# A change to a kernel

A Trainium2 kernel in raw Bass for eight cores. Each change is traced through the code before it is run; then its result is given, and at the end why.

## The inputs

From the reference program:

~~~python
D_MODEL = 1024
BATCH = 4
SEQ = 4096
DEPTH = 2
DEC_BATCH = 128
DEC_SEQ = 8
PAST_LEN = 8192
PAGE_SIZE = 128
N_HEADS = 16
N_KV_HEADS = 2
HEAD_DIM = 64
GROUP = N_HEADS // N_KV_HEADS
ATTN_WIDTH = N_HEADS * HEAD_DIM
KV_WIDTH = N_KV_HEADS * HEAD_DIM
CONV_DIM = D_MODEL
CONV_GROUPS = 16
CONV_WIDTH = 3
WINDOW = 128
BLOCK = 128
N_BUCKETS = 32
MAX_DISTANCE = 128
D_FF = 4 * D_MODEL
N_BRANCH = 2
N_MOD = 6
RMS_EPS = 1e-6
NEG_INF = -1e30
PROJ_COLS = 3 * CONV_DIM + ATTN_WIDTH + 2 * KV_WIDTH + N_BRANCH * D_MODEL
SPLITS = (CONV_DIM, 2 * CONV_DIM, 3 * CONV_DIM, 3 * CONV_DIM + ATTN_WIDTH,
          3 * CONV_DIM + ATTN_WIDTH + KV_WIDTH, 3 * CONV_DIM + ATTN_WIDTH + 2 * KV_WIDTH)
kernel_name = "hybrid_conv_swa_sink_decoder_step"
def setup_inputs(seed: int = 0) -> dict:
    key = jax.random.key(seed)
    ks = jax.random.split(key, 26)
    def nrm(k, shape, scale):
        return jax.random.normal(k, shape, jnp.float32) * scale
    buf = min(WINDOW, PAST_LEN)
    return {
        "x_prompt": nrm(ks[0], (BATCH, SEQ, D_MODEL), 1.0),
        "x_sample": nrm(ks[1], (DEC_BATCH, DEC_SEQ, D_MODEL), 1.0),
        "c_prompt": nrm(ks[2], (BATCH, D_MODEL), 1.0),
        "c_sample": nrm(ks[3], (DEC_BATCH, D_MODEL), 1.0),
        "state_conv": nrm(ks[4], (DEPTH, DEC_BATCH, CONV_WIDTH - 1, CONV_DIM), 1.0),
        "cache_k": nrm(ks[5], (DEPTH, DEC_BATCH, buf, N_KV_HEADS, HEAD_DIM), 1.0),
        "cache_v": nrm(ks[6], (DEPTH, DEC_BATCH, buf, N_KV_HEADS, HEAD_DIM), 1.0),
        "w_ada": nrm(ks[7], (DEPTH, D_MODEL, N_MOD * D_MODEL), 0.3 * D_MODEL ** -0.5),
        "b_ada": nrm(ks[8], (DEPTH, N_MOD * D_MODEL), 0.02),
        "g_pre1": 1.0 + nrm(ks[9], (DEPTH, D_MODEL), 0.05),
        "w_in": nrm(ks[10], (DEPTH, D_MODEL, PROJ_COLS), D_MODEL ** -0.5),
        "conv_w": nrm(ks[11], (DEPTH, CONV_WIDTH, CONV_DIM), CONV_WIDTH ** -0.5),
        "w_br_conv": nrm(ks[12], (DEPTH, CONV_DIM, D_MODEL), CONV_DIM ** -0.5),
        "w_br_attn": nrm(ks[13], (DEPTH, ATTN_WIDTH, D_MODEL), ATTN_WIDTH ** -0.5),
        "w_o": nrm(ks[14], (DEPTH, D_MODEL, D_MODEL), D_MODEL ** -0.5),
        "sinks": nrm(ks[15], (DEPTH, N_HEADS), 0.5),
        "g_post1": 1.0 + nrm(ks[16], (DEPTH, D_MODEL), 0.05),
        "g_pre2": 1.0 + nrm(ks[17], (DEPTH, D_MODEL), 0.05),
        "w_ff1": nrm(ks[18], (DEPTH, D_MODEL, D_FF), D_MODEL ** -0.5),
        "w_ff2": nrm(ks[19], (DEPTH, D_FF, D_MODEL), D_FF ** -0.5),
        "g_post2": 1.0 + nrm(ks[20], (DEPTH, D_MODEL), 0.05),
        "rel_table": nrm(ks[21], (N_BUCKETS, N_HEADS), 0.5),
    }
~~~

## The kernel

This version passes the check below. Parts that the changes do not touch are left out, as marked.

~~~python
import math
from contextlib import ExitStack
import numpy as np
import concourse.bass as bass
import concourse.mybir as mybir
from concourse.bass_utils import run_bass_kernel_spmd
F32 = mybir.dt.float32
BF16 = mybir.dt.bfloat16
AF = mybir.ActivationFunctionType
ALU = mybir.AluOpType
NCORES = 8
D = 1024
NCH = 8
DEPTH = 2
NPB = 18
NSEQ = 16
PROJ = 6400
DFF = 4096
EPS = 1e-6
WCOLS = 256
def _rel_bucket_np(dist):
    n = np.maximum(dist, 0)
    max_exact = 16
    nf = np.maximum(n, 1).astype(np.float32)
    large = max_exact + (np.log(nf / np.float32(max_exact)) / np.float32(math.log(128 / max_exact))
                         * np.float32(32 - max_exact)).astype(np.int32)
    large = np.minimum(large, 31)
    return np.where(n < max_exact, n, large)
def _frev():
    f = np.zeros((33, 383), np.float32)
    for y in range(383):
        dist = 255 - y
        if 0 <= dist < 128:
            f[int(_rel_bucket_np(np.array(dist))), y] = 1.0
        else:
            f[32, y] = 1.0
    return f
# ... lines 38 to 52 left out
def _attn_row_perm():
    rows = []
    for c in range(8):
        rows += list(range(c * 64, (c + 1) * 64))
        rows += list(range((8 + c) * 64, (9 + c) * 64))
    return np.array(rows)
class Signal:
    def __init__(self, sem, name, step, counted):
        self.sem, self.name, self.step = sem, name, step
        self.counted = counted
        self.n = 0
        self.at = {}
    def done(self, ins, *keys):
        ins.then_inc(self.sem, self.step)
        self.n += self.step
        for key in keys:
            assert key not in self.at, (self.name, key)
            self.at[key] = self.n
class Engine:
    def __init__(self, e):
        self.e = e
        self.passed = {}
    def wait_ge(self, sig, *key):
        if sig.counted is None:
            return
        v = sig.counted[key]
        if v > self.passed.get(sig.name, 0):
            self.passed[sig.name] = v
            self.e.wait_ge(sig.sem, v)
T = 384
NTILE = 6
NWSLOT = 11
PER_PASS = 69
W_CG, W_KV, W_Q, W_GATE, W_BG, W_BRC, W_BRA, W_WO, W_FF1, W_FF2 = 0, 8, 9, 13, 21, 25, 29, 33, 37, 53
PARTS = {"sc1": (0, 8, 0, "a"), "sh1": (1, 0, None, "b"), "ga1": (2, 16, 8, "g"),
         "sc2": (3, 32, 16, "a"), "sh2": (4, 24, None, "b"), "ga2": (5, 40, 24, "g")}
MODS = {(0, 1): (0, "ga1"), (0, 2): (0, "sc2"), (0, 3): (0, "sh2"), (0, 4): (0, "ga2"),
# ... lines 90 to 92 left out
    def __init__(self, t):
        self.t, self.group, self.side = t, t // 2, t % 2
        self.has_s = t == NTILE - 1
        self.Tp = 256 if self.has_s else 384
        self.slot = 1 + 3 * self.side
    def lo(self, l):
        return 128 if self.t == 0 and l == 1 else 0
    def ulo(self, l):
        return max(0, self.lo(l) - 2)
    def is_s(self, j):
        return self.has_s and j == 2
    def units(self, l):
        return [(j, quad) for j in range(self.lo(l) // 128, 3) for quad in range(2)]
TL = [Tile(t) for t in range(NTILE)]
def slice_of(kind, m):
    if kind in ("cg", "xc"):
        return W_CG + m, 0 if kind == "cg" else 1
    if kind in ("k", "v"):
        return W_KV, 0 if kind == "k" else 1
    first = {"q": W_Q, "gate": W_GATE, "bg": W_BG, "brc": W_BRC, "bra": W_BRA, "wo": W_WO, "ff1": W_FF1}[kind]
    return first + m // 2, m % 2
def following(t, l):
    if l + 1 < DEPTH:
        return t, l + 1
    return (t + 2, 0) if t + 2 < NTILE else None
def norm_chain(t, l, which, at):
    out = [(at["rms"], ("stat", which, t, l, 7)), (at["rms"], ("rms", which, t, l))]
    nxt = (t, l) if which == "post1" else following(t, l)
    pre = "pre2" if which == "post1" else "pre1"
    for c in range(0, NCH, 2):
        out.append((at["res"][c + 1], ("res", which, t, l, c)))
        if nxt and c > 0:
            out.append((at["res"][c + 1], ("sq", pre) + nxt + (c - 2,)))
    if nxt:
        out.append((at["res"][7], ("sq", pre) + nxt + (6,)))
        out.append((at["pre"], ("rms", pre) + nxt))
        for c in range(0, NCH, 2):
            out.append((at["nrm"][c], ("nrm", pre) + nxt + (c,)))
    return out
AT_WO = {"rms": 1, "res": (3, 3, 5, 5, 7, 7, 9, 9), "pre": 14, "nrm": (15, 15, 16, 16, 17, 17, 18, 18)}
AT_FF1 = {"rms": 1, "res": (3, 3, 4, 4, 6, 6, 8, 8), "pre": 12, "nrm": (12, 12, 13, 13, 15, 15, 17, 17)}
AT_FF2 = {"rms": 1, "res": (1, 1, 3, 3, 5, 5, 7, 7), "pre": 11, "nrm": (11, 11, 11, 11, 13, 13, 13, 13)}
AT_GATE = {"rms": 1, "res": (3, 3, 5, 5, 6, 6, 8, 8), "pre": 12, "nrm": (12, 12, 13, 13, 15, 15, 16, 16)}
def woven(units, extras):
    out, extras = [], list(extras)
    for end, steps in units:
        out += steps
        while extras and extras[0][0] <= end:
            out.append(extras.pop(0)[1])
    return out + [s for _, s in extras]
def dense_block(t, l, kinds, first=0):
    return [(first + i, [("dense", t, l, kind, m)]) for i, (kind, m) in enumerate(kinds)]
def head_block(t, l, kinds, first=0):
    four = tuple(kinds[:4])
    return [(first + 1, [("four", t, l, four, 0)]), (first + 3, [("four", t, l, four, 1)])] + dense_block(t, l, kinds[4:], first + 4)
def pair(t, l, kind, m):
    return [("four", t, l, ((kind, m), (kind, m + 1)), part) for part in range(2)]
def ff2_block(t, l, ms, first=0):
    out = []
    for i, m in enumerate(ms):
        out.append((first + 4 * i + 1, [("ff2", t, l, m, 0)] + ([("stat", "post2", t, l, m - 1)] if m else [])))
        out.append((first + 4 * i + 3, [("ff2", t, l, m, 1)]))
    return out
def conv_block(t, l):
    out = [("dense", t, l, "bg", 0)]
    for m in range(1, NCH):
        out += [("dense", t, l, "bg", m), ("conv", t, l, m - 1)]
    return out + [("conv", t, l, 7)] + pair(t, l, "brc", 0) + [("dense", t, l, "brc", m) for m in range(2, NCH)]
def attention_events(a, b, l):
    units = [(t, l, n) for t in (a, b) for n in range(len(TL[t].units(l)))]
    def score(u, kb):
        return [("sc",) + u + (kb,), ("ex",) + u + (kb,), ("pr",) + u + (kb,)]
    events = [score(units[0], 0), score(units[0], 1)]
    for i, u in enumerate(units):
        more = i + 1 < len(units)
        events.append(score(units[i + 1], 0) if more else [])
        events.append([("wd",) + u] + (score(units[i + 1], 1)[:1] if more else []) + [("fd",) + u] + (score(units[i + 1], 1)[1:] if more else []) + [("fo",) + u])
    return events
def with_attention(work, events):
    cost = [{"conv": 3, "mod": 10, "carry": 0}.get(s[0], 8) for s in work]
    out, done, total, late = [], 0, sum(cost), []
    i = 0
    for s, w in zip(work, cost):
        out.append(s)
        out += late
        late = []
        done += w
        while i < len(events) and done * len(events) >= (i + 0.5) * total:
            out += events[i][:-1]
            late += events[i][-1:]
            i += 1
    return out + late + [x for e in events[i:] for x in e]
def make_plan():
    plan = [("sq", "pre1", 0, 0, c) for c in range(0, NCH, 2)] + [("rms", "pre1", 0, 0)]
    plan += [("mod", 0, "sc1"), ("mod", 0, "sh1")]
    plan += [("nrm", "pre1", 0, 0, c) for c in range(0, NCH, 2)]
    first_b = [(9 + c // 2, ("sq", "pre1", 1, 0, c)) for c in range(0, NCH, 2)] + [(13, ("rms", "pre1", 1, 0))]
    first_b += [(14 + c // 2, ("nrm", "pre1", 1, 0, c)) for c in range(0, NCH, 2)]
    first_b.insert(6, (15, ("h_norm",)))
    cgxc = [(kind, m) for m in range(NCH) for kind in ("cg", "xc")]
    ff1 = [("ff1", m) for m in range(32)]
    for group in range(NTILE // 2):
        for l in range(DEPTH):
            a, b = 2 * group, 2 * group + 1
            def mods(n):
                return [("mod",) + MODS[l, n]] if group == 0 and (l, n) in MODS else []
            last = (group - 1, 1) if l == 0 else (group, 0)
            for t in (a, b):
                p = head_block(t, l, [("q", m) for m in range(6)])
                kv = [("dense", t, l, "k", 0), ("v", t, l)]
                if TL[t].has_s:
                    kv += [("kvout", l, 1), ("kvout", l, 2)]
                p += [(7, kv + ([("diag", group, l)] if t == b else []))] + dense_block(t, l, [("gate", m) for m in range(12)], 8)
                extras = []
                if t == 1 and l == 0:
                    extras = [(1, ("h_aff",)), (5, ("h_kv",))]
                if t == a:
                    extras = first_b if last[0] < 0 else norm_chain(2 * last[0] + 1, last[1], "post2", AT_GATE)
                plan += woven(p, extras)
            plan += mods(1)
            plan += [("dense", a, l, "q", m) for m in (6, 7)]
            work = [("dense", a, l) + s for s in cgxc] + ([("h_u",)] if a == 0 and l == 0 else []) + [("carry", a, l)]
            work += [("dense", b, l, "q", m) for m in (6, 7)] + [("dense", b, l) + s for s in cgxc] + [("carry", b, l)]
            work += mods(2) + conv_block(a, l) + conv_block(b, l) + mods(3)
            plan += with_attention(work, attention_events(a, b, l)) + [("kvcopy", group, l)]
            for t in (a, b):
                order = [("bra", m) for m in range(4)]
                for m in range(4, NCH):
                    order += [("gate", m + 8), ("bra", m)]
                p = dense_block(t, l, order)
                wo = [(13, pair(t, l, "wo", 0))]
                for m in range(2, NCH):
                    wo.append((12 + m, [("dense", t, l, "wo", m)] + ([("stat", "post1", t, l, m - 2)])))
# ... lines 226 to 243 left out
PLAN = make_plan()
def weight_order():
    out, seen = [], set()
    def use(key):
        if key not in seen:
            seen.add(key)
            out.append(key)
# ... lines 251 to 262 left out
WORDER = weight_order()
WINDEX = {key: k for k, key in enumerate(WORDER)}
def emit(nc, counts):
    def din(name, shape):
        return nc.dram_tensor(name, list(shape), F32, kind="ExternalInput").ap()
    def dout(name, shape):
        return nc.dram_tensor(name, list(shape), F32, kind="ExternalOutput").ap()
# ... lines 270 to 280 left out
    sconv = din("sconv", [DEPTH, 128, NCH * 32])
# ... lines 282 to 293 left out
    def sb(name, shape, dt):
        return es.enter_context(nc.sbuf_tensor(name, list(shape), dt))
    signals = {}
    def signal(name, step=1):
        s = Signal(es.enter_context(nc.semaphore(name)), name, step, None if counts is None else counts[name])
        signals[name] = s
        return s
# ... lines 301 to 312 left out
    PT = att[:, 2048:4096].bitcast(BF16).rearrange("p (u k g c q) -> p u k g c q", u=2, k=2, g=2, c=4)
# ... lines 314 to 328 left out
    hh = bflat[:, 5120:6144].rearrange("p (c t) -> p c t", c=NCH)
# ... lines 330 to 335 left out
    diag = sb("diag", [128, 24, 128], BF16)
# ... lines 337 to 342 left out
    ustl = sb("ustl", [128, NCH, 32], F32)
# ... lines 344 to 352 left out
    pall = es.enter_context(nc.psum_tensor("pall", [128, 4096], F32))
    BANK_D, BANK_O = 6, 7
    def bank(i):
        return pall[:, i * 512:(i + 1) * 512]
    ps_full = signal("ps_full")
    a_evac, a_sq, a_norm, a_att, a_set = signal("a_evac"), signal("a_sq"), signal("a_norm"), signal("a_att"), signal("a_set")
    v_evac, v_norm, v_u = signal("v_evac"), signal("v_norm"), signal("v_u")
    v_att, v_mlp, v_set = signal("v_att"), signal("v_mlp"), signal("v_set")
    w_here = [signal("w_here%d" % i, 16) for i in range(NWSLOT)]
# ... lines 362 to 364 left out
    ck_here, cv_here, sc_here = signal("ck_here", 16), signal("cv_here", 16), signal("sc_here", 16)
# ... lines 366 to 382 left out
    def wview(k, kch):
        return wslot[:, k % NWSLOT, :].rearrange("p (c e) -> p c e", c=kch)
    def row(gofs, l):
        return l * 104 + gofs
    def lo_of(which, t, l):
        return 0 if which == "pre1" else TL[t].lo(l)
    def x_of(which, t, l):
        return xpre[TL[t].side] if which == "pre1" and l == 0 and t >= 2 else xT[TL[t].side]
    def wait_x(eng, which, t, l, c):
        if which == "pre1" and l == 0:
            if t >= 2:
                eng.wait_ge(xpre_here[TL[t].side][c // 4], t)
            else:
                eng.wait_ge(x_here[TL[t].side][c // 4], t)
        elif which == "pre1":
            eng.wait_ge(v_norm, "x", "post2", t, l - 1, c)
        else:
            eng.wait_ge(v_norm, "x", "post1", t, l, c)
    def square_of(which, t, m):
        s = TL[t].side
        if which == "post1":
            return big[s][:, 16 + m, :]
        if which == "pre2":
            return big[s][:, 24 + m, :]
        if which == "pre1":
            return big[s][:, m, :]
        return sqr[s][:, m % 2, :]
    AFFINE = {"pre1": (0, 1), "pre2": (3, 4)}
    GAIN = {"wo": (2, "ga1", "post1"), "ff2": (5, "ga2", "post2")}
    PART_OF = {0: "sc1", 1: "sh1", 3: "sc2", 4: "sh2"}
# ... lines 413 to 415 left out
    first_unit = {(t // 2, l): n for t, l, n in reversed(att_units)}
    first_unit = {key: [u for u in att_units if (u[0] // 2, u[1]) == key][0] for key in first_unit}
    last_unit = {key: [u for u in att_units if (u[0] // 2, u[1]) == key][-1] for key in first_unit}
    def tensor_program(pe):
        emptied = {}
        ring = {"dense": 0}
        held = {"attention": False}
        def next_bank():
            ring["dense"] += 1
            return 2 + ring["dense"] % 4 if held["attention"] else ring["dense"] % 6
        def claim(b):
            if b in emptied:
                pe.wait_ge(emptied[b][0], *emptied[b][1])
        def mm(out, lhsT, rhs, start, stop, **kw):
            return pe.e.matmul(out, lhsT=lhsT, rhs=rhs, start=start, stop=stop, **kw)
        def slice_here(k):
            pe.wait_ge(w_here[k % NWSLOT], k)
        def h_ready(which, t, l, c):
            pe.wait_ge(v_norm, "hb", which, t, l, c)
        def operand(kind, t, l, c, lo):
            s = TL[t].side
            if kind == "brc":
                pe.wait_ge(v_evac, "conv", t, l, c)
                return big[s][:, 16 + c, lo:T]
            if kind == "bra":
                pe.wait_ge(v_att, "fo", t, l, len(TL[t].units(l)) - 1)
                return big[s][:, 24 + c, lo:T]
            if kind == "wo":
                pe.wait_ge(v_evac, "merge", t, l, c)
                return big[s][:, c, lo:T]
            h_ready("pre2" if kind == "ff1" else "pre1", t, l, c)
            return hb[s][:, c, lo:T]
        def freed(kind, t, l, m):
            if kind == "xc":
                return (v_u, ("u", t, l, m))
            if kind in ("brc", "bra"):
                return (v_evac, (kind, t, l, m))
            if kind in ("wo", "ff2") and TL[t].has_s:
                return (v_evac, (kind, t, l, m))
            return (a_evac, (kind, t, l, m))
        def first_column(kind, t, l):
            return 0 if kind == "k" else TL[t].ulo(l) if kind in ("cg", "xc") else TL[t].lo(l)
        def dense(t, l, kind, m):
            g = TL[t]
            i, half = slice_of(kind, m)
            k = WINDEX["pass", g.group, l, i]
            lo = first_column(kind, t, l)
            b = next_bank()
            slice_here(k)
            claim(b)
            wv = wview(k, 8)
            for c in range(NCH):
                ins = mm(bank(b)[:, lo:T], wv[:, c, half * 128:(half + 1) * 128], operand(kind, t, l, c, lo), c == 0, c == NCH - 1)
            ps_full.done(ins, (kind, t, l, m), *([("w", k)] if g.side == 1 and half == 1 else []))
            bank_of[kind, t, l, m] = b
            emptied[b] = freed(kind, t, l, m)
# ... lines 472 to 488 left out
        def ff2(t, l, m, half):
# ... lines 490 to 498 left out
            for c in range(16):
                pe.wait_ge(v_mlp, t, l, 16 * half + c)
                ins = mm(bank(b)[:, lo:T], wv[:, c, :], big[g.side][:, 16 * half + c, lo:T], half == 0 and c == 0, half == 1 and c == 15)
            keys = ([("ff2", t, l, m)] if half else []) + ([("w", k)] if g.side == 1 else [])
# ... lines 503 to 507 left out
        def v_tokens(t, l):
            g = TL[t]
            k = WINDEX["pass", g.group, l, W_KV]
            slice_here(k)
            wv = wview(k, 8)
            b = next_bank()
            claim(b)
            for j in range(3):
                for c in range(NCH):
                    h_ready("pre1", t, l, c)
                    ins = mm(bank(b)[:, j * 128:(j + 1) * 128], hb[g.side][:, c, j * 128:(j + 1) * 128], wv[:, c, 128:256], c == 0, c == NCH - 1)
            ps_full.done(ins, ("v", t, l), *([("w", k)] if g.side == 1 and not g.has_s else []))
            bank_of["v", t, l] = b
            emptied[b] = (v_evac, ("v", t, l))
        def kv_tokens(l, j):
            t = NTILE - 1
            k = WINDEX["pass", TL[t].group, l, W_KV]
            wv = wview(k, 8)
            b = next_bank()
            claim(b)
            for c in range(NCH):
                h_ready("pre1", t, l, c)
                ins = mm(bank(b)[:, 0:256], hb[1][:, c, j * 128:(j + 1) * 128], wv[:, c, :], c == 0, c == NCH - 1)
            ps_full.done(ins, ("kvout", l, j), *([("w", k)] if j == 2 else []))
            bank_of["kvout", l, j] = b
            emptied[b] = (a_evac, ("kvout", l, j))
        def halo_norm():
            claim(BANK_O)
            for c in range(NCH):
                pe.wait_ge(a_sq, "h")
                ins = mm(bank(BANK_O)[:, 0:128], ones_m[:], sqh[:, c, :], c == 0, c == NCH - 1)
            ps_full.done(ins, ("h_stats",))
            emptied[BANK_O] = (a_norm, ("h_ln",))
        def halo_u():
            b = next_bank()
            claim(b)
            pe.wait_ge(a_norm, "hh")
            for part in range(2):
                for m in range(NCH):
# ... lines 547 to 550 left out
                        ins = mm(bank(b)[:, o:o + 2], wview(k, 8)[:, c, part * 128:(part + 1) * 128], hh[:, c, 126:128], c == 0, c == NCH - 1)
            ps_full.done(ins, ("h_u",))
            bank_of["h_u"] = b
            emptied[b] = (v_u, ("h_u",))
        def halo_kv():
            b = next_bank()
            claim(b)
            k = WINDEX["pass", 0, 0, W_KV]
            wv = wview(k, 8)
            for c in range(NCH):
                mm(bank(b)[:, 0:128], wv[:, c, 0:128], hh[:, c, :], c == 0, c == NCH - 1)
            for c in range(NCH):
                ins = mm(bank(b)[:, 128:256], hh[:, c, :], wv[:, c, 128:256], c == 0, c == NCH - 1)
            ps_full.done(ins, ("h_kv",))
            bank_of["h_kv"] = b
            emptied[b] = (v_evac, ("h_v",))
        def stat(which, t, l, m):
            b = BANK_D + TL[t].side
            lo = lo_of(which, t, l)
            if m == 0:
                claim(b)
            pe.wait_ge(a_sq, which, t, l, m)
            ins = mm(bank(b)[:, lo:T], ones_m[:], square_of(which, t, m)[:, lo:T], m == 0, m == NCH - 1)
            if m == NCH - 1:
                ps_full.done(ins, ("stats", which, t, l))
                emptied[b] = (a_norm, ("ln", which, t, l))
        def conv(t, l, m):
            g = TL[t]
            lo, Tp = g.lo(l), g.Tp
            b = next_bank()
            claim(b)
            pe.wait_ge(v_u, "u", t, l, m)
            pe.wait_ge(v_u, "carry", t, l)
            pe.wait_ge(v_set, "diag", g.group, l)
            for j in range(3):
                ins = mm(bank(b)[:, lo:Tp], diag[:, j * 8 + m, :], u_p[g.side][:, m, lo + j:j + Tp], j == 0, j == 2)
            if g.has_s:
                for j in range(3):
                    ins = mm(bank(b)[:, Tp:T].rearrange("p (s i) -> p s i", i=8), diag[:, j * 8 + m, :], u_s[:, m, :, j:j + 8], j == 0, j == 2)
            ps_full.done(ins, ("conv", t, l, m))
            bank_of["conv", t, l, m] = b
            emptied[b] = (v_evac, ("conv", t, l, m))
        def scores(t, l, n, kb):
            g = TL[t]
            j, quad = g.units(l)[n]
            qv = big[g.side][:, 24 + 4 * quad:28 + 4 * quad, j * 128:(j + 1) * 128]
            if first_unit[g.group, l] == (t, l, n):
                held["attention"] = True
            claim(0)
            claim(1)
            pe.wait_ge(a_evac, "q", t, l, 4 * quad + 3)
            pe.wait_ge(a_evac, "k", t, l, 0)
            if g.side == 0 and j == 0 and g.group > 0:
                pe.wait_ge(v_u, "kvcopy", g.group - 1, l)
            if g.is_s(j) and kb == 0:
                pe.wait_ge(ck_here, l)
                for sq in range(NSEQ):
                    for gq in range(2):
# ... lines 609 to 616 left out
        def weigh(t, l, n):
# ... lines 618 to 621 left out
            for kb in range(2):
                pe.wait_ge(v_att, "pr", t, l, n, kb)
                for gq in range(2):
                    ins = mm(bank(BANK_D)[gq * 64:(gq + 1) * 64, :], ones64[:], pt[:, kb, gq], kb == 0, kb == 1)
            ps_full.done(ins, ("D", t, l, n))
            emptied[BANK_D] = (v_att, ("fd", t, l, n))
            claim(BANK_O)
            pe.wait_ge(v_evac, "v", t, l)
            if g.is_s(j):
                pe.wait_ge(cv_here, l)
                for gq in range(2):
                    mm(bank(BANK_O)[gq * 64:(gq + 1) * 64, :], vtm[:, l, 6, gq * 64:(gq + 1) * 64], pt[:, 1, gq], True, False, skip_group_check=True)
# ... lines 634 to 645 left out
        def mod(l, part):
            b = next_bank()
            claim(b)
            pe.wait_ge(a_set, "scT")
            for i in range(4):
                k = WINDEX["mod", l, part, i]
# ... lines 652 to 659 left out
            emptied[b] = (v_set, ("mod", l, part))
        pe.wait_ge(v_set, "rell")
        for kb in range(2):
            for b in range(4):
# ... lines 664 to 670 left out
                emptied[4 * kb + b] = (a_set, ("Etab", kb, b))
        pe.wait_ge(v_set, "ones")
        for s in PLAN:
            if s[0] == "dense":
# ... lines 675 to 702 left out
    def scalar_program(act):
        e = act.e
        rstd_user, tmpc_user, exp_user = {}, {}, {}
        def copy(out, in_, **kw):
            return e.activation(out=out, in_=in_, func=AF.Copy, **kw)
        def square(which, t, l, c):
            lo = lo_of(which, t, l)
            wait_x(act, which, t, l, c + 1)
            first = 24 if which == "pre2" else 0
            a_sq.done(e.activation(out=big[TL[t].side][:, first + c:first + c + 2, lo:T], in_=x_of(which, t, l)[:, c:c + 2, lo:T], func=AF.Square),
                      (which, t, l, c), (which, t, l, c + 1))
        def rms(which, t, l):
            s, lo = TL[t].side, lo_of(which, t, l)
            act.wait_ge(ps_full, "stats", which, t, l)
            if s in rstd_user:
                act.wait_ge(v_norm, "r", *rstd_user[s])
            rstd_user[s] = (which, t, l)
            a_norm.done(e.activation(out=rstd[s][:, lo:T], in_=bank(BANK_D + s)[:, lo:T], func=AF.Ln, bias=epsc[:, 0:1]), ("ln", which, t, l))
            act.wait_ge(a_norm, "ln", which, t, l)
            a_norm.done(e.activation(out=rstd[s][:, lo:T], in_=rstd[s][:, lo:T], func=AF.Exp, scale=-0.5), ("rstd", which, t, l))
        def scaled(t, l, kind, m):
            g, lo = TL[t], TL[t].lo(l)
            kg, part, which = GAIN[kind]
            pv = bank(bank_of[kind, t, l, m])
            act.wait_ge(ps_full, kind, t, l, m)
            act.wait_ge(v_set, "der", l, part)
            a_sq.done(e.activation(out=square_of(which, t, m)[:, lo:T], in_=pv[:, lo:T], func=AF.Square), (which, t, l, m))
            a_evac.done(e.activation(out=mixed[g.side][:, m, lo:g.Tp], in_=pv[:, lo:g.Tp], func=AF.Identity, scale=der[:, l, kg, m, 0:1]), (kind, t, l, m))
        def evac(t, l, kind, m):
# ... lines 732 to 751 left out
            elif kind == "gate":
                if g.side == 0 and g.group > 0 and l == 0 and m >= 8:
                    act.wait_ge(v_norm, "t", "pre1", t + 1, 0, (m - 8) // 2)
                if t == 1 and l == 0 and m >= 8:
                    act.wait_ge(a_norm, "hh")
                ins = e.activation(out=big[s][:, m, lo:T], in_=pv[:, lo:T], func=AF.Sigmoid)
            else:
                ins = e.activation(out=big[s][:, m, lo:T], in_=pv[:, lo:T], func=AF.Relu)
            a_evac.done(ins, (kind, t, l, m))
        def kv_block(l, j):
            act.wait_ge(ps_full, "kvout", l, j)
            if l > 0:
                act.wait_ge(kv_out, l - 1, 2)
            a_evac.done(copy(kvout[j], bank(bank_of["kvout", l, j])[:, 0:256]), ("kvout", l, j))
        def exps(t, l, n, kb):
            if kb in exp_user:
                act.wait_ge(v_att, "pr", *exp_user[kb])
            exp_user[kb] = (t, l, n, kb)
            act.wait_ge(ps_full, "sc", t, l, n, kb)
            a_att.done(e.activation(out=expS[:, kb, :], in_=pall[:, 0:1024], func=AF.Exp), ("ex", t, l, n, kb))
        def inverse(t, l, n):
            rv = rD[:, unit_index[t, l, n] % 2]
            act.wait_ge(v_att, "fd", t, l, n)
            a_att.done(e.activation(out=rv, in_=rv, func=AF.Ln), ("lnD", t, l, n))
            act.wait_ge(a_att, "lnD", t, l, n)
            a_att.done(e.activation(out=rv, in_=rv, func=AF.Exp, scale=-1.0), ("rD", t, l, n))
        def halo_norm():
            act.wait_ge(xh_here, "xh")
            a_sq.done(e.activation(out=sqh, in_=xh, func=AF.Square), ("h",))
            act.wait_ge(ps_full, "h_stats")
            a_norm.done(e.activation(out=rstdh, in_=bank(BANK_O)[:, 0:128], func=AF.Ln, bias=epsc[:, 0:1]), ("h_ln",))
            act.wait_ge(a_norm, "h_ln")
            a_norm.done(e.activation(out=rstdh, in_=rstdh, func=AF.Exp, scale=-0.5), ("h_rstd",))
        def halo_affine():
            act.wait_ge(v_norm, "h_t")
            act.wait_ge(v_set, "der", 0, "sh1")
            for c in range(NCH):
                ins = e.activation(out=hh[:, c, :], in_=xh[:, c, :], func=AF.Identity, scale=der[:, 0, 0, c, 0:1], bias=der[:, 0, 1, c, 0:1])
            a_norm.done(ins, ("hh",))
        act.wait_ge(pack_here, "pack")
        a_set.done(e.activation(out=scT[:].rearrange("p c n -> p (c n)"), in_=cinT, func=AF.Silu), ("scT",))
        a_set.done(e.activation(out=es_t, in_=es_t, func=AF.Exp), ("es",))
# ... lines 794 to 798 left out
        for s in PLAN:
# ... lines 800 to 823 left out
            elif s[0] == "h_kv":
                act.wait_ge(ps_full, "h_kv")
                a_evac.done(copy(kT[:, 0, 0, :], bank(bank_of["h_kv"])[:, 0:128]), ("h_k",))
    def vector_program(dve):
        e = dve.e
        tmpn_user, pt_user, held = {}, {}, {"ff1": None}
        def tt(out, a, b, op):
            return e.tensor_tensor(out=out, in0=a, in1=b, op=op)
        def cp(out, in_):
            return e.tensor_copy(out=out, in_=in_)
        def ts(out, in0, s, op):
            return e.tensor_scalar(out=out, in0=in0, scalar1=s, scalar2=None, op0=op)
        def by_seq(l, k, c):
            return der[:, l, k, c, 1:17].unsqueeze(2).to_broadcast([128, 16, 8])
        def by_seq2(l, k, c):
            return der[:, l, k, c:c + 2, 1:17].unsqueeze(3).to_broadcast([128, 2, 16, 8])
        def seqs(v):
            return v.rearrange("p (s i) -> p s i", i=8)
# ... lines 842 to 865 left out
        def residual(which, t, l, c):
            g, lo = TL[t], TL[t].lo(l)
            kind = "wo" if which == "post1" else "ff2"
            mv, xv = mixed[g.side][:, c:c + 2, lo:T], xT[g.side][:, c:c + 2, lo:T]
            dve.wait_ge(a_norm, "rstd", which, t, l)
            dve.wait_ge(a_evac, kind, t, l, c + 1)
            if g.has_s:
# ... lines 873 to 879 left out
        def scaled_sample(l, kind, m):
            t = NTILE - 1
            kg, part, _ = GAIN[kind]
            dve.wait_ge(a_evac, kind, t, l, m)
            v_evac.done(tt(seqs(mixed[1][:, m, 256:T]), seqs(bank(bank_of[kind, t, l, m])[:, 256:T]), by_seq(l, kg, m), ALU.mult), (kind, t, l, m))
        def gated(t, l, m):
# ... lines 886 to 894 left out
            if m == 0:
                dve.wait_ge(sc_here, l)
                v_u.done(cp(u_s[:, :, :, 0:2], ustl[:].rearrange("p c (s r) -> p c s r", r=2)), ("us", l))
                if l > 0:
# ... lines 899 to 904 left out
        def evac(t, l, kind, m):
# ... lines 906 to 908 left out
            elif kind == "brc":
                dve.wait_ge(ps_full, "brc", t, l, m)
                dve.wait_ge(a_evac, "gate", t, l, m)
                v_evac.done(tt(big[s][:, m, lo:T], bank(bank_of["brc", t, l, m])[:, lo:T], big[s][:, m, lo:T], ALU.mult), ("brc", t, l, m))
            elif kind == "bra":
                dve.wait_ge(ps_full, "bra", t, l, m)
                dve.wait_ge(a_evac, "gate", t, l, 8 + m)
                v_evac.done(tt(big[s][:, 8 + m, lo:T], bank(bank_of["bra", t, l, m])[:, lo:T], big[s][:, 8 + m, lo:T], ALU.mult), ("bra", t, l, m))
                dve.wait_ge(v_evac, "bra", t, l, m)
# ... lines 918 to 924 left out
        def squared(t, l, m):
            s, lo = TL[t].side, TL[t].lo(l)
            dve.wait_ge(a_evac, "ff1", t, l, m)
            v_mlp.done(tt(big[s][:, m, lo:T], big[s][:, m, lo:T], big[s][:, m, lo:T], ALU.mult), (t, l, m))
        def convolved(t, l, m):
            s, lo = TL[t].side, TL[t].lo(l)
            dve.wait_ge(ps_full, "conv", t, l, m)
            dve.wait_ge(a_evac, "bg", t, l, m)
            v_evac.done(tt(big[s][:, 16 + m, lo:T], bank(bank_of["conv", t, l, m])[:, lo:T], big[s][:, 16 + m, lo:T], ALU.mult), ("conv", t, l, m))
        def carry(t, l):
            g = TL[t]
            dve.wait_ge(v_u, "u", t, l, 7)
            ins = cp(u_p[g.side][:, :, 0:2], ucarry[:, l])
            if g.has_s:
                v_u.done(ins, ("carry", t, l))
                return
            v_u.done(ins, ("head", t, l))
            if t == 0:
                v_u.done(ts(u_p[0][:, :, 128:130], u_p[0][:, :, 128:130], hmask, ALU.mult))
            dve.wait_ge(v_u, "head", t, l)
            v_u.done(cp(ucarry[:, l], u_p[g.side][:, :, T:T + 2]), ("carry", t, l))
        def values(t, l):
            g = TL[t]
            dve.wait_ge(ps_full, "v", t, l)
            v_evac.done(cp(vtm[:, l, g.slot:g.slot + 3, :].rearrange("p a b -> p (a b)"), bank(bank_of["v", t, l])[:, 0:T]), ("v", t, l))
# ... lines 950 to 977 left out
        def denominator(t, l, n):
            j, quad = TL[t].units(l)[n]
            dve.wait_ge(ps_full, "D", t, l, n)
            dve.wait_ge(a_set, "es")
            if TL[t].group == 2:
                dve.wait_ge(kv_out, l, 2)
            v_att.done(tt(rD[:, unit_index[t, l, n] % 2], bank(BANK_D).rearrange("p (c q) -> p c q", c=4),
                          es_t[:, l * 8 + 4 * quad:l * 8 + 4 * quad + 4].unsqueeze(2).to_broadcast([128, 4, 128]), ALU.add), ("fd", t, l, n))
        def attended(t, l, n):
            j, quad = TL[t].units(l)[n]
            dve.wait_ge(ps_full, "O", t, l, n)
            dve.wait_ge(a_att, "rD", t, l, n)
            v_att.done(tt(big[TL[t].side][:, 24 + 4 * quad:28 + 4 * quad, j * 128:(j + 1) * 128], bank(BANK_O).rearrange("p (c q) -> p c q", c=4),
                          rD[:, unit_index[t, l, n] % 2], ALU.mult), ("fo", t, l, n))
        def diagonals(group, l):
            if (group, l) != (0, 0):
                last = (2 * group + 1, 0) if l else (2 * group - 1, 1)
                dve.wait_ge(ps_full, "conv", *last, 7)
            dve.wait_ge(v_set, "identb")
            dve.wait_ge(pack_here, "pack")
            for j in range(3):
                for c in range(NCH):
                    col = row(32, l) + j * 8 + c
                    ins = ts(diag[:, j * 8 + c, :], identb[:], vecsT[:, col:col + 1], ALU.mult)
            v_set.done(ins, ("diag", group, l))
        def kv_copy(group, l):
            if group == 2:
                return
            dve.wait_ge(v_evac, "v", 2 * group + 1, l)
            dve.wait_ge(a_evac, "k", 2 * group + 1, l, 0)
            v_u.done(cp(vtm[:, l, 0, :], vtm[:, l, 6, :]))
            v_u.done(cp(kT[:, l, 0, :], kT[:, l, 6, :]), ("kvcopy", group, l))
# ... lines 1010 to 1039 left out
        for s in PLAN:
# ... lines 1041 to 1074 left out
            elif s[0] == "h_aff":
                dve.wait_ge(xh_here, "xh")
                dve.wait_ge(a_norm, "h_rstd")
                v_norm.done(tt(xh, xh, rstdh.unsqueeze(1).to_broadcast([128, NCH, 128]), ALU.mult), ("h_t",))
            elif s[0] == "h_u":
# ... lines 1080 to 1085 left out
    def gpsimd_program(pool):
        e = pool.e
        for k, key in enumerate(WORDER):
            if k >= NWSLOT:
                pool.wait_ge(ps_full, "w", k - NWSLOT)
            w_here[k % NWSLOT].done(e.dma_start(out=wslot[:, k % NWSLOT, :], in_=wsource(key)), (k,))
            for l in range(DEPTH):
                if key == (("pass", 0, 0, W_FF1), ("pass", 2, 0, W_FF1 - 1))[l]:
                    if l > 0:
                        pool.wait_ge(ps_full, "O", NTILE - 1, l - 1, 5)
                    ck_here.done(e.dma_start(out=kcT[:].rearrange("p s t -> p (s t)"), in_=ckT[l]), (l,))
                    cv_here.done(e.dma_start(out=vc[:].rearrange("p s t -> p (s t)"), in_=cvk[l]), (l,))
    def sync_program(sp):
        e = sp.e
        def load(sig, buf, t, half):
            cs = slice(4 * half, 4 * half + 4)
            sig.done(e.dma_start(out=buf[:, cs, :], in_=xin[t, :, cs, :]), (t,))
        setup_here.done(e.dma_start(out=att[:, 0:655], in_=setup), ("setup",))
        pack_here.done(e.dma_start(out=pack[:], in_=lasting), ("pack",))
        for half in range(2):
            load(x_here[0][half], xT[0], 0, half)
        sp.wait_ge(w_here[9], 9)
        for half in range(2):
            load(x_here[1][half], xT[1], 1, half)
        xh_here.done(e.dma_start(out=xh, in_=xh_d), ("xh",))
        sc_here.done(e.dma_start(out=ustl[:].rearrange("p c t -> p (c t)"), in_=sconv[0]), (0,))
        for s in PLAN:
            if s[0] == "kvcopy" and s[2] == 1 and s[1] < 2:
                b = 2 * s[1] + 1
                sp.wait_ge(v_att, "fo", b, 1, len(TL[b].units(1)) - 1)
                for half in range(2):
                    load(xpre_here[0][half], xpre[0], b + 1, half)
            elif s[0] == "nrm" and s[1] == "pre1" and s[3] == 0 and s[2] >= 2 and s[4] == 6:
                t = s[2]
                for half in range(2):
                    for q in (2 * half, 2 * half + 1):
                        sp.wait_ge(y_out[TL[t].side][q], t - 2)
                    load(x_here[TL[t].side][half], xT[TL[t].side], t, half)
            elif s[0] == "res" and s[1] == "post2" and s[3] == 1:
                t, c = s[2], s[4] + 1
                sp.wait_ge(v_norm, "x", "post2", t, 1, c)
                y_out[TL[t].side][c // 2].done(e.dma_start(out=yout[t, :, c - 1:c + 1, :], in_=xT[TL[t].side][:, c - 1:c + 1, :]), (t,))
            elif s[0] == "ff2" and s[2] == 1 and s[3:] == (7, 1) and TL[s[1]].side == 0 and s[1] + 3 < NTILE:
                sp.wait_ge(ps_full, "ff2", s[1], 1, 7)
                for half in range(2):
                    load(xpre_here[1][half], xpre[1], s[1] + 3, half)
            elif s[0] == "kvout":
                l, j = s[1], s[2]
                sp.wait_ge(a_evac, "kvout", l, j)
                kv_out.done(e.dma_start(out=kvp[l] if j == 1 else kvsn[l], in_=kvout[j]), (l, j))
            elif s[0] == "carry" and s[1] == NTILE - 1:
                l = s[2]
                sp.wait_ge(v_u, "u", NTILE - 1, l, 7)
                convp_out.done(e.dma_start(out=convp[l], in_=utail[:].rearrange("p c t -> p (c t)")), (l,))
                convs_out.done(e.dma_start(out=convs[l], in_=ustl[:].rearrange("p c t -> p (c t)")), (l,))
                if l + 1 < DEPTH:
                    sp.wait_ge(convs_out, l)
                    sc_here.done(e.dma_start(out=ustl[:].rearrange("p c t -> p (c t)"), in_=sconv[l + 1]), (l + 1,))
            elif s[0] == "dense" and s[1] == 2 and s[3:] == ("ff1", 4):
                l = s[2]
                sp.wait_ge(ps_full, "ff1", 2, l, 4)
                cache_out.done(e.dma_start(out=ks[l], in_=ck[l][:, 8:128, :]), ("k", l))
                cache_out.done(e.dma_start(out=vs[l], in_=cv[l][:, 8:128, :]), ("v", l))
        sp.wait_ge(cache_out, "v", DEPTH - 1)
        sp.wait_ge(kv_out, DEPTH - 1, 2)
        sp.wait_ge(convp_out, DEPTH - 1)
        sp.wait_ge(convs_out, DEPTH - 1)
        for s in range(2):
            for q in range(4):
                sp.wait_ge(y_out[s][q], NTILE - 2 + s)
    with es:
        with nc.Block() as block:
            @block.tensor
            def _(e):
                tensor_program(Engine(e))
            @block.scalar
            def _(e):
                scalar_program(Engine(e))
            @block.vector
            def _(e):
                vector_program(Engine(e))
            @block.gpsimd
            def _(e):
                gpsimd_program(Engine(e))
            @block.sync
            def _(e):
                sync_program(Engine(e))
    return {name: s.at for name, s in signals.items()}
def build_program():
    counts = emit(bass.Bass("TRN2", target_bir_lowering=False), None)
    nc = bass.Bass("TRN2", target_bir_lowering=False)
    emit(nc, counts)
    return nc
_CACHE = {}
def _prep(x_prompt, x_sample, c_prompt, c_sample, state_conv, cache_k, cache_v,
# ... lines 1181 to 1188 left out
    def wtile(w):
        L, K, N = w.shape
        return np.ascontiguousarray(w.reshape(L, K // 128, 128, N // WCOLS, WCOLS).transpose(0, 3, 2, 1, 4)).reshape(
            L, N // WCOLS, 128, (K // 128) * WCOLS)
# ... lines 1193 to 1213 left out
    def chunks(rows):
        return np.ascontiguousarray(rows.reshape(-1, NCH, 128).transpose(2, 1, 0))
# ... lines 1216 to 1223 left out
    for core in range(NCORES):
# ... lines 1225 to 1260 left out
    def rows(a, n):
        return a.reshape(128, NCH, n).transpose(2, 1, 0).reshape(n, D)
    for core in range(NCORES):
# ... lines 1264 to 1280 left out
def kernel(**inputs):
    in_maps = _prep(**inputs)
    if "nc" not in _CACHE:
        _CACHE["nc"] = build_program()
    res = run_bass_kernel_spmd(_CACHE["nc"], in_maps, core_ids=list(range(NCORES)))
    return _assemble(res.results)
~~~

## The check

Each version is built for the chip and then run in the instruction-level simulator with its race detector on. The run must end, and the outputs must be finite and agree with the reference within bounds. A version can fail by a data race, a semaphore race, a deadlock, NaN or inf, wrong values, a read of memory that it has not written, or a refusal by the build. The simulator fills memory that was never written with NaN and refuses most reads of bytes that still belong to an earlier tile.

## Change 1, to the kernel above

~~~diff
--- before.py
+++ after.py
@@ -124,15 +124,15 @@
         if nxt and c > 0:
             out.append((at["res"][c + 1], ("sq", pre) + nxt + (c - 2,)))
     if nxt:
-        out.append((at["res"][7], ("sq", pre) + nxt + (6,)))
+        out.append((at["sq"], ("sq", pre) + nxt + (6,)))
         out.append((at["pre"], ("rms", pre) + nxt))
         for c in range(0, NCH, 2):
             out.append((at["nrm"][c], ("nrm", pre) + nxt + (c,)))
     return out
-AT_WO = {"rms": 1, "res": (3, 3, 5, 5, 7, 7, 9, 9), "pre": 14, "nrm": (15, 15, 16, 16, 17, 17, 18, 18)}
-AT_FF1 = {"rms": 1, "res": (3, 3, 4, 4, 6, 6, 8, 8), "pre": 12, "nrm": (12, 12, 13, 13, 15, 15, 17, 17)}
-AT_FF2 = {"rms": 1, "res": (1, 1, 3, 3, 5, 5, 7, 7), "pre": 11, "nrm": (11, 11, 11, 11, 13, 13, 13, 13)}
-AT_GATE = {"rms": 1, "res": (3, 3, 5, 5, 6, 6, 8, 8), "pre": 12, "nrm": (12, 12, 13, 13, 15, 15, 16, 16)}
+AT_WO = {"rms": 1, "res": (3, 3, 5, 5, 7, 7, 9, 9), "sq": 11, "pre": 14, "nrm": (15, 15, 16, 16, 17, 17, 18, 18)}
+AT_FF1 = {"rms": 1, "res": (3, 3, 4, 4, 6, 6, 8, 8), "sq": 9, "pre": 12, "nrm": (12, 12, 13, 13, 15, 15, 17, 17)}
+AT_FF2 = {"rms": 1, "res": (1, 1, 3, 3, 5, 5, 7, 7), "sq": 7, "pre": 11, "nrm": (11, 11, 11, 11, 13, 13, 13, 13)}
+AT_GATE = {"rms": 1, "res": (3, 3, 5, 5, 6, 6, 8, 8), "sq": 9, "pre": 12, "nrm": (12, 12, 13, 13, 15, 15, 16, 16)}
 def woven(units, extras):
     out, extras = [], list(extras)
     for end, steps in units:
@@ -153,11 +153,18 @@
         out.append((first + 4 * i + 1, [("ff2", t, l, m, 0)] + ([("stat", "post2", t, l, m - 1)] if m else [])))
         out.append((first + 4 * i + 3, [("ff2", t, l, m, 1)]))
     return out
-def conv_block(t, l):
-    out = [("dense", t, l, "bg", 0)]
+def conv_work(a, b, l):
+    out = [("dense", a, l, "bg", 0)]
     for m in range(1, NCH):
-        out += [("dense", t, l, "bg", m), ("conv", t, l, m - 1)]
-    return out + [("conv", t, l, 7)] + pair(t, l, "brc", 0) + [("dense", t, l, "brc", m) for m in range(2, NCH)]
+        out += [("dense", a, l, "bg", m), ("conv", a, l, m - 1)]
+    out += [("dense", b, l, "bg", 0), ("conv", a, l, 7), ("dense", b, l, "bg", 1), ("conv", b, l, 0)]
+    for m in range(NCH):
+        out.append(("dense", a, l, "brc", m))
+        if m < 6:
+            out += [("dense", b, l, "bg", m + 2), ("conv", b, l, m + 1)]
+        elif m == 6:
+            out.append(("conv", b, l, 7))
+    return out + pair(b, l, "brc", 0) + [("dense", b, l, "brc", m) for m in range(2, NCH)]
 def attention_events(a, b, l):
     units = [(t, l, n) for t in (a, b) for n in range(len(TL[t].units(l)))]
     def score(u, kb):
@@ -186,9 +193,6 @@
     plan = [("sq", "pre1", 0, 0, c) for c in range(0, NCH, 2)] + [("rms", "pre1", 0, 0)]
     plan += [("mod", 0, "sc1"), ("mod", 0, "sh1")]
     plan += [("nrm", "pre1", 0, 0, c) for c in range(0, NCH, 2)]
-    first_b = [(9 + c // 2, ("sq", "pre1", 1, 0, c)) for c in range(0, NCH, 2)] + [(13, ("rms", "pre1", 1, 0))]
-    first_b += [(14 + c // 2, ("nrm", "pre1", 1, 0, c)) for c in range(0, NCH, 2)]
-    first_b.insert(6, (15, ("h_norm",)))
     cgxc = [(kind, m) for m in range(NCH) for kind in ("cg", "xc")]
     ff1 = [("ff1", m) for m in range(32)]
     for group in range(NTILE // 2):
@@ -197,23 +201,29 @@
             def mods(n):
                 return [("mod",) + MODS[l, n]] if group == 0 and (l, n) in MODS else []
             last = (group - 1, 1) if l == 0 else (group, 0)
-            for t in (a, b):
-                p = head_block(t, l, [("q", m) for m in range(6)])
+            def q_k_v(t):
                 kv = [("dense", t, l, "k", 0), ("v", t, l)]
                 if TL[t].has_s:
                     kv += [("kvout", l, 1), ("kvout", l, 2)]
-                p += [(7, kv + ([("diag", group, l)] if t == b else []))] + dense_block(t, l, [("gate", m) for m in range(12)], 8)
-                extras = []
-                if t == 1 and l == 0:
-                    extras = [(1, ("h_aff",)), (5, ("h_kv",))]
-                if t == a:
-                    extras = first_b if last[0] < 0 else norm_chain(2 * last[0] + 1, last[1], "post2", AT_GATE)
-                plan += woven(p, extras)
+                return head_block(t, l, [("q", m) for m in range(6)]) + [(7, kv)]
+            def gates(first, last):
+                return [("gate", m) for m in range(first, last)]
+            if (group, l) == (0, 0):
+                extras = [(7, ("sq", "pre1", b, 0, c)) for c in range(0, NCH, 2)] + [(9, ("rms", "pre1", b, 0))]
+                extras += [(9, ("nrm", "pre1", b, 0, c)) for c in range(0, NCH, 2)]
+                plan += woven(q_k_v(a) + dense_block(a, l, gates(0, 2), 8), extras)
+                plan += woven(q_k_v(b), [])
+                p = dense_block(a, l, gates(2, 6)) + dense_block(b, l, gates(0, 6), 4)
+                p += dense_block(a, l, gates(6, 12), 10) + dense_block(b, l, gates(6, 12), 16)
+                plan += woven(p, [(2, ("h_norm",)), (5, ("diag", group, l)), (5, ("h_aff",)), (9, ("h_kv",))])
+            else:
+                plan += woven(q_k_v(a) + dense_block(a, l, gates(0, 12), 8), norm_chain(2 * last[0] + 1, last[1], "post2", AT_GATE))
+                plan += woven(q_k_v(b) + dense_block(b, l, gates(0, 12), 8), [(7, ("diag", group, l))])
             plan += mods(1)
             plan += [("dense", a, l, "q", m) for m in (6, 7)]
             work = [("dense", a, l) + s for s in cgxc] + ([("h_u",)] if a == 0 and l == 0 else []) + [("carry", a, l)]
             work += [("dense", b, l, "q", m) for m in (6, 7)] + [("dense", b, l) + s for s in cgxc] + [("carry", b, l)]
-            work += mods(2) + conv_block(a, l) + conv_block(b, l) + mods(3)
+            work += mods(2) + conv_work(a, b, l) + mods(3)
             plan += with_attention(work, attention_events(a, b, l)) + [("kvcopy", group, l)]
             for t in (a, b):
                 order = [("bra", m) for m in range(4)]
@@ -457,6 +467,8 @@
             return 0 if kind == "k" else TL[t].ulo(l) if kind in ("cg", "xc") else TL[t].lo(l)
         def dense(t, l, kind, m):
             g = TL[t]
+            if (kind, m, g.side) == ("q", 6, 0):
+                held["attention"] = True
             i, half = slice_of(kind, m)
             k = WINDEX["pass", g.group, l, i]
             lo = first_column(kind, t, l)
@@ -516,7 +528,7 @@
                 for c in range(NCH):
                     h_ready("pre1", t, l, c)
                     ins = mm(bank(b)[:, j * 128:(j + 1) * 128], hb[g.side][:, c, j * 128:(j + 1) * 128], wv[:, c, 128:256], c == 0, c == NCH - 1)
-            ps_full.done(ins, ("v", t, l), *([("w", k)] if g.side == 1 and not g.has_s else []))
+            ps_full.done(ins, ("v", t, l), *([("w", k)] if g.side == 1 and not g.has_s and (t, l) != (1, 0) else []))
             bank_of["v", t, l] = b
             emptied[b] = (v_evac, ("v", t, l))
         def kv_tokens(l, j):
@@ -557,11 +569,12 @@
             claim(b)
             k = WINDEX["pass", 0, 0, W_KV]
             wv = wview(k, 8)
+            pe.wait_ge(a_norm, "hh")
             for c in range(NCH):
                 mm(bank(b)[:, 0:128], wv[:, c, 0:128], hh[:, c, :], c == 0, c == NCH - 1)
             for c in range(NCH):
                 ins = mm(bank(b)[:, 128:256], hh[:, c, :], wv[:, c, 128:256], c == 0, c == NCH - 1)
-            ps_full.done(ins, ("h_kv",))
+            ps_full.done(ins, ("h_kv",), ("w", k))
             bank_of["h_kv"] = b
             emptied[b] = (v_evac, ("h_v",))
         def stat(which, t, l, m):
@@ -594,8 +607,6 @@
             g = TL[t]
             j, quad = g.units(l)[n]
             qv = big[g.side][:, 24 + 4 * quad:28 + 4 * quad, j * 128:(j + 1) * 128]
-            if first_unit[g.group, l] == (t, l, n):
-                held["attention"] = True
             claim(0)
             claim(1)
             pe.wait_ge(a_evac, "q", t, l, 4 * quad + 3)
@@ -1104,11 +1115,11 @@
         pack_here.done(e.dma_start(out=pack[:], in_=lasting), ("pack",))
         for half in range(2):
             load(x_here[0][half], xT[0], 0, half)
-        sp.wait_ge(w_here[9], 9)
+        sp.wait_ge(w_here[10], 10)
         for half in range(2):
             load(x_here[1][half], xT[1], 1, half)
+        sp.wait_ge(w_here[13 % NWSLOT], 13)
         xh_here.done(e.dma_start(out=xh, in_=xh_d), ("xh",))
-        sc_here.done(e.dma_start(out=ustl[:].rearrange("p c t -> p (c t)"), in_=sconv[0]), (0,))
         for s in PLAN:
             if s[0] == "kvcopy" and s[2] == 1 and s[1] < 2:
                 b = 2 * s[1] + 1
@@ -1144,6 +1155,8 @@
             elif s[0] == "dense" and s[1] == 2 and s[3:] == ("ff1", 4):
                 l = s[2]
                 sp.wait_ge(ps_full, "ff1", 2, l, 4)
+                if l == 0:
+                    sc_here.done(e.dma_start(out=ustl[:].rearrange("p c t -> p (c t)"), in_=sconv[0]), (0,))
                 cache_out.done(e.dma_start(out=ks[l], in_=ck[l][:, 8:128, :]), ("k", l))
                 cache_out.done(e.dma_start(out=vs[l], in_=cv[l][:, 8:128, :]), ("v", l))
         sp.wait_ge(cache_out, "v", DEPTH - 1)
~~~

### Trace

1. Hunks, in order.
   - `norm_chain` and `AT_*`: the last pre-norm square (c = 6) gets its own place, "sq".
   - `conv_work` replaces two `conv_block` calls: tile a's brc is interleaved with tile b's bg and conv.
   - `make_plan`: for group 0, layer 0 the order is q/k/v of a, two gates of a, q/k/v of b, then mixed gates. h_norm, diag, h_aff and h_kv move.
   - `dense`: `held["attention"]` is set at q 6 of side 0. `scores`: that setting is removed.
   - `v_tokens`: ("w", k) is dropped for (1, 0). `halo_kv`: a wait on "hh" is added and ("w", k) is signalled.
   - `sync_program`: waits for w 10 and w 13; the sconv[0] load into `ustl` moves to ff1 4 of tile 2.

2. Squares moved. Are the extras still sorted, as `woven` requires? WO: res 9, sq 11, pre 14. FF1: 8, 9, 12. FF2: 7, 7, 11. GATE: 8, 9, 12. They never decrease, so each rms still follows its four squares. The bank is merely held a little longer. Rows 30 and 31 of `big` (pre2) or 6 and 7 (pre1) are written later than before. Their next writers follow the rms, which waits on "stats".

3. Weight slots in the first block. The body of `weight_order` is partly left out; taking first use in plan order, with four slices per mod (`for i in range(4)`):
   - mods sc1 and sh1 are k = 0..7;
   - Q0, Q1, Q2 are 8, 9, 10; KV is 11; G0..G5 are 12..17;
   - one mod is 18..21; Q3 is 22; CG0..7 are 23..30.

   Load k waits for the release of k - 11. Loads 11..18 need mods 0..7, released early. Loads 19..21 need Q0..Q2, released by q of b. Load 22 needs KV, k = 11.

4. Who signals ("w", 11)? `v_tokens` skips it for (1, 0), and `halo_kv` does it with `ps_full.done(ins, ("h_kv",), ("w", k))`. The key is recorded once, so the `assert` in `done` holds. h_kv comes at unit 9, before Q3 is used. The move is also needed: h_kv now runs after v of b and reads `wv`, so an earlier release would have let load 22 overwrite slot 0. Loads 23..28 need G0..G5, all released by b's gates before CG is used. CG7 (30) needs 19, a mod slice. No cycle.

5. Later weights. mods(2) is 31..34, needing up to 23 (CG0, released by b's xc 0). BG0..3 are 35..38 and BRC0..3 are 39..42, needing up to 31. During the interleaving at most eight BG and BRC slices are live, below 11 slots. mods(3), 43..46, ends by needing 35 (BG0), released by b's bg 1, which stands earlier. In other groups the order BG then BRC is likewise kept.

6. SP waits: can they hang, or be met by another increment? Load 10 waits for nothing. Load 13 needs mod slice 2, used before any halo work. The next increment of `w_here[2]` is load 24, which needs G1 released by b's gate 3, unit 7. h_norm stands after unit 2; there PE waits for `a_sq` "h", ACT for `xh_here`, and SP issues that only after its wait. So load 24 is ordered after the wait. Slot 10 likewise: load 21 needs q 5 of b, which needs `x_here[1]`, issued after SP's wait.

7. Halo chain. PE `halo_norm` claims bank 7, whose earlier user is the pre1 statistics of tile 1; `claim` waits for its "ln". ACT squares xh, waits "h_stats", and makes h_rstd. DVE runs diag, then "h_t"; ACT makes "hh"; PE's h_kv waits for "hh". Each engine meets h_norm, diag, h_aff, h_kv in the same plan order, so no wait points forward.

8. Can gates or q of b overwrite halo data? `hh` is `bflat[:, 5120:6144]`. If `bflat` is tile 1's `big`, as the t == 1 wait suggests, that is rows 13 to 15, written by gates only after attention. Gates m >= 8 of t = 1 wait for "hh". The places of `xh`, `sqh` and `rstdh` are left out. q of b now writes rows 24..29 before h_norm, and gates 0 and 1 of b precede h_aff; a conflict would require the unseen views to lie there. Nothing printed shows that.

9. Squares of b occupy rows 0..7 of `big[1]`; b's gates write the same rows later. ACT has by then waited for "stats" in `rms`, so PE has finished reading. Gates of a write `big[0]` only, after tile 0's own rms.

10. `held` earlier. From q 6 of a the ring uses `2 + ring % 4`, banks 2..5, leaving 0 and 1 to scores. Scores still `claim(0)` and `claim(1)`, so the last dense users must be emptied. q 6 of side 0 is never in `head_block` (m < 6), so it comes once per (group, layer). Where `held` goes back to False is left out; the marking point moves only earlier, and the previous block's attention events precede it in the plan.

11. `conv_work`: does every reader follow its writer? a's brc 0 waits for "conv" of a for c = 0..7; conv a 7 was emitted two dense items earlier. b's sequence is bg 0, bg 1, conv 0, then (bg m+2, conv m+1) up to bg 7, conv 6 at m = 5, and conv 7 at m = 6. All eight appear once, before b's brc. conv b waits for "u", "carry" and "diag", all earlier. Rows: a's brc writes `big[0]` 0..7, b's bg writes `big[1]` 16..23; disjoint. The item costs sum as before, so the attention events keep their spacing. DVE and ACT follow the same order.

12. Halo keys and values. h_k is evacuated on ACT before q 7 of a, whose `a_evac` count scores wait for; the counter covers it. h_v stands on DVE before any "pr", on which weigh waits; the DVE dispatch for it is left out.

13. `ustl`: the first reader is `gated` of tile 5, with `dve.wait_ge(sc_here, l)`. The load is queued after ff1 4 of tile 2, layer 0, far earlier in the plan, and the second load still follows `convs_out`. No reader precedes it.

14. Weighing. No fault appears in the printed lines. The riskiest new access is h_kv's late read of the KV slot and `hh`, closed by the moved ("w", k) and `pe.wait_ge(a_norm, "hh")`. The residual risk is the unseen placement of `sqh` and `rstdh`. The forecast is a pass.

Verdict before the run: it passes the check (chance of passing: 77 in 100).

### Result

The version passed the check. It also gave the right result on a Trainium2 chip.

## Why change 1 passed

A near version failed with a data race:

~~~text
RaceCondition: Single-core race (core 0)
READ(big1) without proper synchronization with prior op WRITE(big1) which is Activation instruction #48, but this READ is only synchronized with Activation instructions through #46.
Prior Instruction I-19852 : ACT Activation out=[dt.bfloat16@big1_set+5120:[[12288, 128], [1, 128]]] in=[dt.float32@big1_set+1536:[[6144, 128], [1, 128]], dt.float32@der_set+136:[[1632, 128], [1, 1]], dt.float32@der_set:[[1632, 128], [1, 1]], 0] func=ActivationFunctionType.Identity 
[cut]
~~~

From that version to this one:

~~~diff
--- before.py
+++ after.py
@@ -570,4 +570,5 @@
             k = WINDEX["pass", 0, 0, W_KV]
             wv = wview(k, 8)
+            pe.wait_ge(a_norm, "hh")
             for c in range(NCH):
                 mm(bank(b)[:, 0:128], wv[:, c, 0:128], hh[:, c, :], c == 0, c == NCH - 1)
~~~

The weak place is `halo_kv`, whose matmuls read `hh[:, c, :]`, written on ACT by `halo_affine`. The line that holds it is `pe.wait_ge(a_norm, "hh")`, the only line that differs from the near version.

Without it, the nearest printed wait in `halo_kv` is `claim(b)`. In the plan `h_aff` follows unit 5 and `h_kv` unit 9. Outside attention the ring has six banks, and each gate takes one; `halo_norm` uses `BANK_O`, outside the ring. So `h_kv` reuses the bank of unit 4, gate 0 of tile 1, and waits only for that evacuation. On ACT the order is gate 0, gate 1, then the eight `hh` writes.

The message fits this count: PE is synchronized through Activation #46 (likely gate 0) and the write is #48 (`hh` c = 0, by its offset 5120). The write's `big1_set+5120` and `Identity` match `hh`. The reader is cut off; likely it is the first `h_kv` matmul.

The starting kernel also lacked the wait. There `h_aff` followed the first half of the q `four`, and the bank claimed for `h_kv` likely belonged to a q of tile 1 evacuated after `hh`; the body of `four` is left out. The rule, from the message: a read must be synchronized with its own writer, and an earlier ACT count does not cover a later write.

The trace in hindsight. The forecast was right. Step 7 decided it with "PE's h_kv waits for "hh"", and step 14 names that line; neither shows that `claim` would have stopped at gate 0.

Step 2 is false in "are written later than before" for `AT_FF2`: its place stays 7; the others move 9 to 11, 8 to 9 and 8 to 9. Its "held a little longer" is not borne out by the plan: the "pre" places, where `rms` emits the "ln" that frees the bank, do not move. Step 11 is false in "two dense items earlier": between conv a 7 and brc a 0 stand one dense and one conv.

Step 12 is false in "whose `a_evac` count scores wait for" for the first units: with quad 0, `4 * quad + 3` is 3, and q 3 of a is evacuated long before h_k. What covers their read is `claim(0)` and `claim(1)`: the last six ring users before q 6 are gates 7 to 11 of tile 1 and a mod, so at least one of the two claims waits for a gate evacuated on ACT after h_k.

Step 8's guess that `bflat` is tile 1's `big` is supported by the message: `hh` starts at 5120 of `big1` and its input at float32 offset 1536. The places of `sqh` and `rstdh` are still unprinted, but the run reported no race there. Steps 3 and 5 rested on the partly unseen `weight_order`, step 12 on an unseen dispatch.

To carry over. When a plan is reordered, recount which earlier evacuation each bank claim waits for: a reader that was covered only through its claimed bank needs its own wait once its writer moves behind that evacuation on the writing engine.
